# Transformer block: three attention head types, gated branches, output projection, gated MLP

A Trainium2 kernel in Tile, and a series of changes to it. Each change is traced through the code, then its result is given.

The kernel projects 256 rows of width 2048 through `w_in`, runs three groups of attention heads, gates and merges the branches into `m`, projects `m` through `w_out` onto the residual, and ends with a gated MLP. Operands are split into a high and a low F32R part, and `product` sums three matmuls of 128 partitions by 512 columns in a PSUM bank. `project_pair` handles two column blocks at once by a seven-product scheme over the chunks in `acts.wc`, and handles the other chunks plainly with `rest`. Each weight pair that `weights` or `parts` splits advances `split_count`, and `behind` hangs transposes, fetches and writes of the next operand on later counts. Tile orders reads and writes from program order, and `tc.keep_in_program_order` pins chosen loads and copies on their engine.

## The inputs

The reference program's inputs, by name, type and shape:

~~~text
x: float32 [1, 256, 2048]
g_mix: float32 [1, 2048]
w_in: float32 [1, 2048, 12288]
q_gain: float32 [1, 12, 128]
k_gain: float32 [1, 12, 128]
w_branch: float32 [1, 2048, 2048]
w_out: float32 [1, 2048, 2048]
g_ffn: float32 [1, 2048]
w_gu: float32 [1, 2048, 11264]
w_down: float32 [1, 5632, 2048]
rel_bias: float32 [32, 12]
~~~

## The kernel

This version passes the check below. Parts that the changes do not touch are left out, as marked.

~~~python
from contextlib import ExitStack
import numpy as np
import concourse.bass as bass
import concourse.tile as tile
from concourse import mybir
from concourse._compat import with_exitstack
F32 = mybir.dt.float32
F32R = mybir.dt.float32r
U16 = mybir.dt.uint16
AF = mybir.ActivationFunctionType
ALU = mybir.AluOpType
AX = mybir.AxisListType
PSUM = bass.MemoryType.PSUM
DRAM = bass.MemoryType.DRAM
P = 128
D = 2048
S = 256
NT = S // P
KT = D // P
HD = 128
H_A, H_B, H_C = 4, 6, 6
N_BRANCH = 3
NH = H_A + H_B + H_C
H_SOFT = H_B + H_C
D_FF = 5632
NF = D_FF // P
NB = 512
EPS = 1e-6
SCALE = HD ** -0.5
N_BUCKETS = 32
MAX_DISTANCE = 2048
NEG = -1e30
NDIST = 3 * P
PAR_AT = (0, KT, 2 * KT, 2 * KT + H_SOFT, 2 * KT + 2 * H_SOFT)
NPAR = PAR_AT[-1]
def distance_tables():
# ... lines 37 to 47 left out
    extra = np.concatenate([np.tile(causal, (H_B, 1)), np.tile(dilated, (H_C, 1))])
    return onehot, extra.astype(np.float32)
@with_exitstack
def hybrid_block(ctx: ExitStack, tc: tile.TileContext, x, rel_bias, w_in, w_branch, w_out, w_gu, w_down, xT, gains,
# ... lines 52 to 55 left out
    consts = ctx.enter_context(tc.tile_pool(name="consts", bufs=1))
    small = ctx.enter_context(tc.tile_pool(name="small", bufs=2))
    acc = ctx.enter_context(tc.tile_pool(name="acc", bufs=2, space=PSUM))
    tr = ctx.enter_context(tc.tile_pool(name="tr", bufs=2, space=PSUM))
    pat = ExitStack()
    att = pat.enter_context(tc.tile_pool(name="att", bufs=1, space=PSUM))
    dram = ctx.enter_context(tc.tile_pool(name="dram", bufs=1, space=DRAM))
    consts.tile([P, 344], F32, name="fill")
    par = consts.tile([P, NPAR], F32, name="par")
    nc.scalar.dma_start(par, gains)
    g1, g2, q_gain, k_gain = (par[:, a:b] for a, b in zip(PAR_AT, PAR_AT[1:]))
    ident = consts.tile([P, P], F32, name="ident")
# ... lines 68 to 70 left out
    def pool(stack, name, side, bufs=1):
        return stack.enter_context(tc.tile_pool(name=name, bufs=bufs, side=side, reuse_waits="tile"))
    h2_stack, ph1, pm, pgx = ExitStack(), ExitStack(), ExitStack(), ExitStack()
    LINE = 512
    pool(ctx, "rim", "right").tile([P, (LINE - 32) // 4], F32, name="rim")
# ... lines 76 to 79 left out
    def half_kb(dt=F32):
        return scratch.tile([P, NB], dt, name="sc")
    turn = ["ps", "qs"]
    def banks():
        turn.reverse()
        return [acc.tile([P, NB], F32, name=turn[1]) for _ in range(2)]
    def fetch(dst, src):
        tc.keep_in_program_order(nc.sync.dma_start(dst, src))
    def split(hi, lo, src, pin=False):
        for op in nc.scalar.copy(hi, src), nc.vector.tensor_sub(lo, src, hi.bitcast(F32)):
            if pin:
                tc.keep_in_program_order(op)
    def raw_weights(w, row0, c, col0):
        raw = wpool.tile([P, 2, NB], F32, name="w_raw", bufs=4)
        src = w[row0 + c * P: row0 + (c + 2) * P, col0: col0 + NB].rearrange("(k p) n -> p k n", p=P)
        return raw, nc.sync.dma_start(raw, src)
    split_count = [0]
    at_split = {}
    def after_split():
        split_count[0] += 1
        for step in at_split.pop(split_count[0], ()):
            step()
    def behind(n, step, *args):
        at_split.setdefault(n, []).append(lambda: step(*args))
    def weights(w, row0, k0, nk, col0):
        for c in range(k0, nk, 2):
            raw = raw_weights(w, row0, c, col0)[0]
            hi = wpool.tile([P, 2, NB], F32R, name="w_hi")
            lo = wpool.tile([P, 2, NB], F32R, name="w_lo")
            split(hi, lo, raw)
            after_split()
            for k in range(2):
                yield c + k, hi[:, k, :], lo[:, k, :]
    stages, slow_stages = [], []
    def advance(queue):
        while queue:
            try:
                next(queue[0])
                return
            except StopIteration:
                queue.pop(0)
    def finish_stages(queue):
        while queue:
            advance(queue)
    def project(acts, k0, w, row0, nk, col0, ps=None, done=0, upto=None):
        ps = ps or banks()
        for k, w_hi, w_lo in weights(w, row0, done, upto or nk, col0):
            if k:
                advance(stages)
            if k % 2 == 0 and k:
                advance(slow_stages)
            for t in range(NT):
                product(ps[t], *acts.plain(t, k0 + k), w_hi, w_lo, k == 0, k == nk - 1)
        return ps
    def by_turns(ps, w):
        return ps.rearrange("p (j l) -> p j l", l=2), w.rearrange("p (l j) -> p j l", l=2)
    def product(ps, ah, al, wh, wl, start=False, stop=False):
        how = dict(skip_group_check=True)
        (ps, wh), (_, wl) = by_turns(ps, wh), by_turns(ps, wl)
        nc.tensor.matmul(ps, ah, wh, start=start, stop=False, **how)
        nc.tensor.matmul(ps, ah, wl, start=False, stop=False, **how)
        nc.tensor.matmul(ps, al, wh, start=False, stop=stop, **how)
    def rsqrt_mean(dst, ss, n, cols, engine=nc.vector):
        v = small.tile([P, cols], F32, name=f"rs_v{cols}")
        engine.tensor_scalar(v, ss, 1.0 / n, EPS, op0=ALU.mult, op1=ALU.add)
        y = small.tile([P, cols], F32, name=f"rs_y{cols}")
        nc.scalar.activation(y, v, AF.Ln)
        nc.scalar.activation(y, y, AF.Exp, scale=-0.5)
        t = small.tile([P, cols], F32, name=f"rs_t{cols}")
        for it in range(2):
            engine.tensor_mul(t, y, y)
            engine.tensor_mul(t, t, v)
            engine.tensor_scalar(t, t, -0.5, 1.5, op0=ALU.mult, op1=ALU.add)
            engine.tensor_mul(dst if it else y, y, t)
    def transpose4(src):
        pt = tr.tile([P, 4, P], F32, name="tr")
        for i in range(4):
            nc.tensor.transpose(pt[:, i, :], src[:, i * P:(i + 1) * P], ident)
        return pt
    class Columns:
        def __init__(self, pl, name, nk):
            self.hi, self.lo = (pl.tile([P, nk, S], F32R, name=f"{name}_{n}") for n in ("hi", "lo"))
        def put(self, c, t, src, pin=False):
            k, q = slice(4 * c, 4 * c + 4), slice(t * P, (t + 1) * P)
            split(self.hi[:, k, q], self.lo[:, k, q], src, pin)
        def plain(self, t, k):
            return self.hi[:, k, t * P:(t + 1) * P], self.lo[:, k, t * P:(t + 1) * P]
    def sum_steps(t0, t1):
        a11, a12, a21, a22 = (a[:, 2 * kh:2 * kh + 2, :] for a in (t0, t1) for kh in range(2))
        yield nc.vector.tensor_sub(a22, a21, a22)
        yield nc.vector.tensor_sub(a21, a11, a21)
        yield nc.vector.tensor_sub(a11, a22, a11)
        yield nc.vector.tensor_add(a12, a12, a11)
    def sums(t0, t1):
        for _ in sum_steps(t0, t1):
            pass
    SUM_AT = {3: (1, 0), 5: (1, 1), 6: (0, 0), 7: (0, 1)}
    class Sums:
        def __init__(self, pl, name, wc, alloc=True):
            self.wc, self.name, self.s = wc, name, {}
            if alloc:
                for c in wc:
                    self.place(pl, c)
        def place(self, pl, c):
            self.s[c] = [pl.tile([P, 4, S], F32R, name=f"{self.name}_s{n}{c}") for n in ("hi", "lo")]
        def put_sums(self, c, t0, t1, whole=None):
            sums(t0, t1)
            if whole is not None:
                split(*self.s[c], whole)
            else:
                for t, a in enumerate((t0, t1)):
                    split(*[x[:, :, t * P:(t + 1) * P] for x in self.s[c]], a)
        def form(self, f, c, j):
            if f in SUM_AT:
                kh, t = SUM_AT[f]
                return [x[:, 2 * kh + j, t * P:(t + 1) * P] for x in self.s[c]]
            return self.plain(*{1: (0, 4 * c + j), 2: (0, 4 * c + 2 + j), 4: (1, 4 * c + 2 + j)}[f])
    class Chunks(Sums):
        def __init__(self, pl, name, n, wc, alloc=True):
            super().__init__(pl, name, wc, False)
            self.t = {}
            if alloc:
                for c in range(n):
                    self.place(pl, c)
        def place(self, pl, c):
            if c in self.wc:
                super().place(pl, c)
                self.t[c] = [[pl.tile(sh, F32R, name=f"{self.name}_{t}{n}{c}") for n in ("hi", "lo")]
                             for t, sh in enumerate(([P, 4, P], [P, 2, P]))]
            else:
                self.t[c] = [pl.tile([P, 4, S], F32R, name=f"{self.name}_{n}{c}") for n in ("hi", "lo")]
        def put(self, c, t, src, pin=False):
            if c in self.wc:
                split(*self.t[c][t], src[:, 2:4] if t else src, pin)
            else:
                split(*[x[:, :, t * P:(t + 1) * P] for x in self.t[c]], src, pin)
        def plain(self, t, k):
            c, i = k // 4, k % 4
            if c in self.wc:
                return [x[:, i - 2 if t else i] for x in self.t[c][t]]
            return [x[:, i, t * P:(t + 1) * P] for x in self.t[c]]
    class Both(Sums):
        def __init__(self, pl, cols, wc):
            super().__init__(pl, "b", wc)
            self.plain = cols.plain
    WC = (0, 1)
    quarters = [6]
    def load(w, k, col0, pl=None, pin=False, queue=None):
        raw = pl.tile([P, 2, NB], F32, name="g_raw", bufs=quarters[0] if pl is gx else 4) if pl else wpool.tile([P, 2, NB], F32, name="w_raw", bufs=4)
        (queue or (nc.sync.dma_start if w is w_down and not pin else fetch))(raw, w[k * P:(k + 2) * P, col0:col0 + NB].rearrange("(k p) n -> p k n", p=P))
        return raw
    def parts(src):
        hi = wpool.tile([P, 2, NB], F32R, name="w_hi")
        lo = wpool.tile([P, 2, NB], F32R, name="w_lo")
        split(hi, lo, src)
        advance(stages)
        in_pairs[0] += 1
        if in_pairs[0] % 2:
            advance(slow_stages)
        after_split()
        return hi, lo
    in_pairs = [0]
    def snapshot(ps):
        sb = half_kb()
        nc.scalar.copy(sb, ps)
        return sb
    def add_into(dsts, srcs):
        for d, a in zip(dsts, srcs):
            tc.keep_in_program_order(nc.vector.tensor_add(d, d, a))
    def quarter(acts, w, kh, col0):
        return [load(w, 4 * c + 2 * kh, col0, gx) for c in acts.wc]
    def by_dma(w, colA):
        return w is w_in or (w is w_gu and colA == 0)
    def begin_pair(acts, w, colA, colB, seed=False):
        b11, b12 = (quarter(acts, w, 0, col0) for col0 in (colA, colB))
        p11 = [parts(b) for b in b11]
        u = [gx.tile([P, 2, NB], F32, name="u") for _ in acts.wc]
        for a, b, d in zip(b11, b12, u):
            nc.vector.tensor_add(d, a, b)
        if by_dma(w, colA):
            for c, b in zip(acts.wc, b12):
                rows = w[(4 * c + 2) * P:(4 * c + 4) * P, colB:colB + NB].rearrange("(k p) n -> p k n", p=P)
                tc.keep_in_program_order(nc.gpsimd.dma_start(b, rows, accum_op=ALU.add))
        b21 = quarter(acts, w, 1, colA)
        return p11, b12, u, b21, [parts(b) for b in (u if seed else b21)], seed
    def project_pair(acts, w, colA, colB, begun=None, nxt=None):
        cols = (colA, colB)
        X, Y = banks()
        Z, V = others()
        def form(ps, f, srcs, start, stop, split=False):
            for i, c in enumerate(acts.wc):
                wh, wl = srcs[i] if split else parts(srcs[i])
                for j in range(2):
                    product(ps, *acts.form(f, c, j), wh[:, j], wl[:, j], start and i + j == 0,
                            stop and i + j == len(acts.wc))
        def rest(n, k, p0, p1, start=False, stop=False, raw=None):
            wh, wl = parts(raw or load(w, k, cols[n]))
            for t, ps in ((1, p1), (0, p0)):
                for j in range(2):
                    product(ps, *acts.plain(t, k + j), wh[:, j], wl[:, j], bool(start and t == 1 and j == 0), stop and j == 1)
        ks = [k for c in range(KT // 4) if c not in acts.wc for k in (4 * c, 4 * c + 2)]
        p11, b12, u, b21, second, seed = begun or begin_pair(acts, w, colA, colB)
        form(X, 1, p11, True, True, True)
        if seed:
            nc.scalar.copy(Y, X)
            form(Z, 5, second, True, True, True)
            nc.scalar.copy(V, Z)
            form(Y, 2, b21, False, False)
        else:
            s1 = snapshot(X)
            form(Y, 2, second, True, False, True)
            form(Z, 5, u, True, True)
            z5 = snapshot(Z)
        first = [load(w, k, cols[1]) for k in ks[:2]]
        b22 = quarter(acts, w, 1, colB)
        rest(1, ks[0], Z, V, start=not seed, raw=first[0])
        rest(1, ks[1], Z, V, raw=first[1])
        add_into(u, b22)
        form(X, 6, u, False, True)
        x2 = snapshot(X)
        middle = ks[2:1 + len(ks) // 2]
        for k in middle:
            rest(1, k, Z, V)
        if not by_dma(w, colA):
            add_into(b12, b22)
        form(X, 7, b12, False, True)
        x3 = snapshot(X)
        for k in ks[2 + len(middle):]:
            rest(1, k, Z, V, stop=k == ks[-1])
        if seed:
            nc.vector.tensor_sub(x3, V, x3)
            c22 = x3
        else:
            nc.vector.tensor_sub(z5, z5, x3)
            c22 = half_kb()
            nc.vector.tensor_add(c22, V, z5)
        form(Z, 3, b22, False, True)
        c12 = half_kb()
        nc.vector.tensor_sub(c12, Z, x2)
        for k in ks[:2]:
            rest(0, k, Y, X)
        add_into(u, b21)
        form(X, 4, u, False, False)
        for k in ks[2:]:
            rest(0, k, Y, X, stop=k == ks[-1])
        ahead = begin_pair(*nxt) if nxt else None
        c11 = Y
        if not seed:
            c11 = half_kb()
            nc.vector.tensor_add(c11, Y, s1)
        return (c11, X, c12, c22), ahead
    def idle(n):
        nothing = tr.tile([P, NB], F32, name="tr")
        ones = nc.const_aps.tensor(1.0, [P, NB], mybir.dt.bfloat16)
        for _ in range(n):
            tc.keep_in_program_order(nc.tensor.matmul(nothing, ones[:, :P], ones, start=True, stop=True))
    x1 = dram.tile([NT, P, D], F32, name="x1")
    p1 = pool(ph1, "p1", "left")
    o_raw = p1.tile([P, NH, S], F32, name="o_raw")
    h = Columns(ph, "h", KT)
    hs = Both(ph, h, WC)
    pa = pool(pat, "pa", "left", 2)
    def load_x(c, queue):
        xc = [half_kb() for _ in range(NT)]
        for t in range(NT):
            queue(xc[t], x[t * P:(t + 1) * P, c * NB:(c + 1) * NB])
        return xc
    def squares(xc, dst, c):
        for t in range(NT):
            nc.scalar.activation(half_kb(), xc[t], AF.Square, accum_out=dst[:, t, c:c + 1])
    ss1 = small.tile([P, NT, 4], F32, name="ss1", bufs=1)
    rstd = small.tile([P, NT], F32, name="rstd", bufs=1)
    gq = consts.tile([P, H_SOFT], F32, name="gq")
    V0 = 2 * NH * HD
    G0 = 3 * NH * HD + D + NB
    ONE_BY_ONE, BOTH = 4, 8
    x_raw = o_raw
    def fetch_x(k, n):
        fetch(x_raw[:, k:k + n, :], xT[:, k:k + n, :])
    def pairs_of_rows(k, col):
        return w_in[k * P:(k + 2) * P, col:col + NB].rearrange("(k p) n -> p k n", p=P)
    RAW = {(k, col): wpool.tile([P, 2, NB], F32, name="w_raw", bufs=4) for k in range(0, ONE_BY_ONE, 2) for col in (V0, G0)}
# ... lines 362 to 371 left out
    def x_high(k):
        nc.scalar.activation(h.hi[:, k, :], x_raw[:, k, :], AF.Copy, scale=g1[:, k:k + 1])
    def x_low(k):
        return nc.vector.scalar_tensor_tensor(h.lo[:, k, :], x_raw[:, k, :], g1[:, k:k + 1], h.hi[:, k, :].bitcast(F32),
                                       op0=ALU.mult, op1=ALU.subtract)
    first_banks = {V0: banks(), G0: banks()}
    how = dict(skip_group_check=True, stop=False)
    def first_products(col, k, hi, lo):
        for n, w in ((0, hi), (1, hi), (0, lo)):
            for t in range(NT):
                out, cols = by_turns(first_banks[col][t], w[:, k % 2])
                nc.tensor.matmul(out, h.plain(t, k)[n], cols, start=k + n == 0 and w is hi, **how)
    with tc.manual_schedule(engines={mybir.EngineType.PE, mybir.EngineType.DVE, mybir.EngineType.Activation}):
        for k in range(ONE_BY_ONE):
            if k % 2 == 0:
                words = {col: [wpool.tile([P, 2, NB], F32R, name=n) for n in ("w_hi", "w_lo")] for col in (V0, G0)}
# ... lines 388 to 399 left out
    def rest_of_x():
        for k in range(BOTH, KT):
            x_high(k)
            tc.keep_in_program_order(x_low(k))
            if k % 2 == 0:
                rows.append(load_x(len(rows), fetch))
            if k in (12, 13, 15):
                squares(rows[(12, 13, 15).index(k)], ss1, (12, 13, 15).index(k))
            yield
    def first_norm():
        for c in range(3, 4):
            squares(rows[c], ss1, c)
            yield
        sst = small.tile([P, NT], F32, name="sst", bufs=1)
        nc.vector.tensor_reduce(sst, ss1, op=ALU.add, axis=AX.X)
        rsqrt_mean(rstd, sst, D, NT, nc.gpsimd)
        yield
    def sums_of_h():
        chunks = [x_raw[:, 4 * c:4 * c + 4, :] for c in WC]
        def gain(c):
            tc.keep_in_program_order(nc.vector.tensor_mul(chunks[c], chunks[c],
                                                          g1[:, 4 * c:4 * c + 4, None].to_broadcast([P, 4, S])))
            return sum_steps(*(chunks[c][:, :, t * P:(t + 1) * P] for t in range(NT)))
        def put(n):
            split(*hs.s[WC[n]], chunks[n], True)
# ... lines 425 to 440 left out
    for k in range(ONE_BY_ONE, BOTH, 2):
# ... lines 442 to 444 left out
        for col in (V0, G0):
            raw = wpool.tile([P, 2, NB], F32, name="w_raw", bufs=4)
            fetch(raw, pairs_of_rows(k, col))
            hi, lo = (wpool.tile([P, 2, NB], F32R, name=n) for n in ("w_hi", "w_lo"))
# ... lines 449 to 460 left out
    def keep_before(blk, fill=0.0):
        nc.gpsimd.affine_select(out=blk, in_=blk, compare_op=ALU.is_gt, fill=fill, base=0,
                                pattern=[[0, 2], [1, P]], channel_multiplier=-1)
# ... lines 464 to 467 left out
    neg = pa.tile([P, 2 * P], F32R, name="neg", bufs=1)
    nc.scalar.copy(neg, signs[:, :2 * P])
    neg_after, neg_ones = neg[:, :P], neg[:, P:]
    vec = dram.tile([H_SOFT, NDIST], F32, name="vec")
    def parameters():
# ... lines 473 to 482 left out
        pb = tr.tile([P, 4 * P], F32, name="tr")
# ... lines 484 to 492 left out
    def backwards(a):
        return a[..., ::-1]
    W0, W1 = 2 * S, 2 * P
    def diag_blocks(a):
        return (a[:, 0:W0].rearrange("p (h q) -> p h q", h=2)[:, :, 0:P],
                a[:, W0:W0 + W1].rearrange("p (h q) -> p h q", h=2))
    def finish(h0, po):
        nc.scalar.copy(o_raw[:, h0:h0 + 2, :], po)
    def stick_breaking(hl, qT, kT, v):
        z = att.tile([P, 2 * NB], F32, name="att")
# ... lines 503 to 508 left out
        l = pa.tile([P, n], F32, name="p", bufs=1)
# ... lines 510 to 512 left out
        sp = pa.tile([P, n], F32, name="pT", bufs=1)
        sp_hi = pa.tile([P, n], F32R, name="sp_hi", bufs=1)
        lo = half_kb(F32R), pa.tile([P, W1], F32R, name="sp_lo", bufs=1)
# ... lines 516 to 528 left out
        c = att.tile([P, 2 * NB], F32, name="att")
# ... lines 530 to 539 left out
        po = tr.tile([P, 2, S], F32, name="tr")
# ... lines 541 to 546 left out
    def softmax_pair(h0, hl, qT, kT, v, bias):
        s = att.tile([P, 2 * NB], F32, name="att")
# ... lines 549 to 554 left out
        p = pa.tile([P, n], F32, name="p", bufs=1)
# ... lines 556 to 559 left out
        st = pa.tile([P, 3, 4], F32, name="sm_st")
# ... lines 561 to 572 left out
        pT2 = pa.tile([P, 6 * P], F32, name="pT", bufs=1)
        pTs = [pT2[:, :3 * P], pT2[:, 3 * P:]]
        for i in range(2):
            pt = tr.tile([P, 4 * P], F32, name="tr")
# ... lines 577 to 583 left out
        po = tr.tile([P, 2, S], F32, name="tr")
# ... lines 585 to 589 left out
    def turn_out(src, room):
        halves = room[:, NB:].bitcast(U16).rearrange("p (b n) -> p b n", b=2)
        tc.keep_in_program_order(nc.scalar.copy(halves, src.bitcast(U16).rearrange("p (n b) -> p b n", b=2)))
        turned = room[:, :NB].bitcast(U16).rearrange("p (k q) -> p k q", k=8)
        tc.keep_in_program_order(nc.scalar.dma_start_transpose(turned, halves.rearrange("p b n -> p (b n)")))
    def turn_in(room):
        words = room[:, NB:]
        turned = room[:, :NB].bitcast(U16).rearrange("p (b k q) -> p b k q", b=2, k=4)
        tc.keep_in_program_order(nc.scalar.copy(words.bitcast(U16).rearrange("p (k q b) -> p b k q", b=2, k=4), turned))
        return words.rearrange("p (k q) -> p k q", k=4)
    joined = []
    def rows_to_columns(g, sbs, dst):
        if g:
            ss = pa.tile([P, 4 * NT * 2], F32, name="ss", bufs=1)
# ... lines 604 to 611 left out
            rr = pa.tile([P, 4 * NT * 2], F32, name="rr", bufs=1)
            rsqrt_mean(rr, ss, HD, 4 * NT * 2)
            yield
        for i, sb in enumerate(sbs):
# ... lines 616 to 626 left out
            else:
                nc.scalar.copy(d, pt)
            joined.append(j)
        yield
    def until_joined(g):
        while len(joined) < 4 * (g + 1):
            yield
    def attention(g, qT, kT, v):
        biases = []
        if g:
            for hl in (0, 2):
                bias = pa.tile([P, 2, S], F32, name="bias")
                nc.sync.dma_start(bias, bass.AP(tensor=vec.tensor, offset=vec.offset + (4 * g - H_A + hl) * NDIST,
                                                  ap=[[1, P], [NDIST, 2], [1, S]]))
                biases.append(bias)
# ... lines 642 to 644 left out
            else:
                yield from stick_breaking(hl, qT, kT, v)
            yield
    gate_mem = dram.tile([3, 4, NT, P, NB], F32, name="gate_mem")
    def opened(gt, src, t):
        return nc.scalar.activation(gt, src, AF.Sigmoid, scale=rstd[:, t:t + 1])
    def keep_gate(c, b, srcs, late=(None, None)):
        for t in reversed(range(NT)):
            gt = kept[c, b][t] if (c, b) in kept else half_kb()
            def keep(t, gt):
                if (c, b) in unopened:
                    op = nc.scalar.copy(gt, srcs[t])
                else:
                    op = opened(gt, srcs[t], t)
                if late[t] is not None:
                    tc.keep_in_program_order(op)
                if (c, b) not in kept:
                    nc.gpsimd.dma_start(gate_mem[b, c, t], gt)
            if late[t] is None:
                keep(t, gt)
            else:
                behind(split_count[0] + late[t], keep, t, gt)
    heads = {}
    def keep_v(g, ps):
        heads["v", g] = v = pa.tile([P, NT, NB], F32, name="v")
        def scaled():
            while not in_pairs[0]:
                yield
            for t in range(NT):
                tc.keep_in_program_order(nc.scalar.activation(v[:, t, :], ps[t], AF.Copy, scale=rstd[:, t:t + 1]))
            yield
        if g:
            finish_stages([scaled()])
        else:
            stages.append(scaled())
    def attend(g):
        slow_stages.append(until_joined(g))
        slow_stages.append(attention(g, *heads["qk", g], heads["v", g]))
        slow_stages.append(mark(g))
    done = []
    def mark(g):
        done.append(g)
        return
        yield
    def finish_heads(g):
        while g not in done:
            advance(slow_stages)
    def keep_qk(g, q0, q1, k0, k1):
        sbs = []
        if not g:
            q_scale = small.tile([P, NT], F32, name="sst", bufs=1)
            nc.gpsimd.tensor_scalar(q_scale, rstd, SCALE, None, op0=ALU.mult)
        for t, (src, own) in enumerate(((q0, True), (q1, False), (k0, True), (k1, True))):
            sb = src if own else half_kb()
            nc.scalar.activation(sb, src, AF.Copy, scale=(rstd if g or t >= NT else q_scale)[:, t % NT:t % NT + 1])
            sbs.append(sb)
        heads["qk", g] = qkT = [pa.tile([P, 4, S], F32, name=f"{n}T") for n in "qk"]
        if g:
            stages.append(rows_to_columns(g, sbs, qkT))
        else:
            slow_stages.append(rows_to_columns(g, sbs, qkT))
            slow_stages.append(attention(g, *qkT, heads["v", g]))
            slow_stages.append(mark(g))
    chunks = [(c, b) for c in range(4) for b in range(3)]
    chunks = chunks[4:] + chunks[:4]
    unopened = chunks[:4]
    rooms = [o_raw[:, k:k + 4, :].rearrange("p k q -> p (k q)") for k in range(0, NH, 4)]
    def keep_in(rooms, first, second):
        kept[first], kept[second] = ([room[:, n:n + NB] for room in rooms] for n in (0, NB))
    kept = {}
    keep_in(rooms[:2], (0, 0), (0, 1))
    units = [("v", 0), ("gate", chunks[0]), ("qk", 0), ("qk", 1), ("vv", (1, 2)), ("qk", 2), ("qk", 3),
             ("vg", (3, chunks[1]))]
    units += [("gates", chunks[i:i + 2]) for i in range(2, len(chunks), 2)]
    def gate_col(c, b):
        return 3 * NH * HD + b * D + c * NB
    def pair_of(kind, what):
        if kind == "qk":
            return hs, w_in, what * NB, NH * HD + what * NB
        if kind == "gates":
            return hs, w_in, gate_col(*what[0]), gate_col(*what[1])
        if kind == "vv":
            return hs, w_in, V0 + what[0] * NB, V0 + what[1] * NB
        if kind == "vg":
            return hs, w_in, V0 + what[0] * NB, gate_col(*what[1])
    def in_turn():
        turn.reverse()
        return [acc.tile([P, NB], F32, name=turn[1]) for _ in range(2)]
    def beside():
        return [acc2.tile([P, NB], F32, name=n) for n in "zv"]
    def split_o(k):
        split(o.hi[:, k:k + 4, :], o.lo[:, k:k + 4, :], o_raw[:, k:k + 4, :], True)
    others = in_turn
    ahead = None
    for (kind, what), after in zip(units, units[1:] + [(None, None)]):
        if kind == "gates" and what[0] == chunks[6]:
            finish_stages(slow_stages)
            pat.close()
            acc2 = ctx.enter_context(tc.tile_pool(name="acc2", bufs=1, space=PSUM))
# ... lines 744 to 746 left out
            rooms[2:2] = [turned.tile([P, 2 * NB], F32, name="room") for _ in range(NT)]
# ... lines 748 to 755 left out
        else:
            ps = project(h, 0, w_in, 0, KT, V0 + what * NB if kind == "v" else gate_col(*what),
                         *((first_banks[V0 if kind == "v" else G0], BOTH) if what in (0, chunks[0]) else ()))
            ahead = begin_pair(*nxt) if nxt else None
        if kind != "v":
            finish_stages(stages)
        if kind == "v":
            keep_v(what, ps)
        elif kind == "vv":
            finish_heads(0)
            for i, g in enumerate(what):
                keep_v(g, ps[NT * i:NT * (i + 1)])
            attend(1)
        elif kind == "vg":
            finish_heads(1)
            keep_v(what[0], ps[:NT])
            keep_gate(*what[1], ps[NT:])
            attend(3)
        elif kind == "qk":
            if what == 3:
                finish_heads(1)
            keep_qk(what, *ps)
            if what == 2:
                attend(2)
        elif kind == "gate":
            keep_gate(*what, ps)
        else:
            keep_gate(*what[0], ps[:2], (1, None))
            keep_gate(*what[1], ps[2:], (3, 2))
    pgx.close()
    m = Columns(pool(pm, "pm", "right"), "m", KT)
    pair_stack = ExitStack()
    m_sums = Both(pool(pair_stack, "ms", "right"), m, (0,))
    gx = pool(pair_stack, "gx3", "right", 2)
    LAST_H = 2
    def into_m(c, t, room, words):
        words.append(turn_in(room))
        m.put(c, t, words[-1], True)
    def to_m(c, srcs, rooms, out_at, in_at):
        n, words = split_count[0], []
        for t in range(NT):
            behind(n + out_at[t], turn_out, srcs[t], rooms[t])
            behind(n + in_at[t], into_m, c, t, rooms[t], words)
        if c in m_sums.wc:
            behind(n + in_at[1] + 1, lambda: m_sums.put_sums(c, *words))
    def take_gate(gt, src):
        gt.append(half_kb())
        fetch(gt[-1], src)
    behind(split_count[0] + 1, split_o, 8)
    behind(split_count[0] + 3, split_o, 12)
    ahead_gates = {}
    for c in range(4):
        turning = [rooms[(NT * c + t) % len(rooms)] for t in range(NT)]
        ms = [room[:, :NB] for room in turning]
        for b, (k0, nk) in enumerate(((0, H_A), (H_A, H_B), (H_A + H_B, H_C))):
            gt = ahead_gates.pop((c, b), None) or list(kept.get((c, b), ()))
            for t in range(NT):
                if (c, b) in unopened:
                    behind(split_count[0] + 1 + t, lambda t, gt: tc.keep_in_program_order(opened(gt[t], gt[t], t)), t, gt)
                elif not gt:
                    behind(split_count[0] + 1 + t, take_gate, gt, gate_mem[b, c, t])
            after = (c, b + 1) if b + 1 < N_BRANCH else (c + 1, 0)
            if after in unopened:
                ahead_gates[after] = []
                for t in range(NT):
                    behind(split_count[0] + 1 + t, take_gate, ahead_gates[after], gate_mem[after[1], after[0], t])
            ps = project(o, k0, w_branch, k0 * P, nk, c * NB)
            if (c, b) == (3, 2):
                ahead = begin_pair(m_sums, w_out, 0, NB)
            for t in range(NT):
                if b == 0:
                    nc.vector.tensor_mul(ms[t], ps[t], gt[t])
                else:
                    nc.vector.tensor_mul(gt[t], ps[t], gt[t])
                    nc.vector.tensor_add(ms[t], ms[t], gt[t])
        if c == unopened[-1][0]:
            tc.keep_in_program_order(nc.scalar.preload_act_table_set("natural_log_exp_and_others"))
        to_m(c, ms, turning, *(((4, 7), (10, 12)) if c < 3 else ((3, 4), (8, 8))))
    def out_of_rows(src, rooms, pl, name, bufs):
        rooms.append(pl.tile([P, 2, NB], F32, name=name, bufs=bufs).rearrange("p k n -> p (k n)"))
        turn_out(src, rooms[-1])
    def into_h(c, t, rooms):
        words = turn_in(rooms[t])
        nc.vector.tensor_mul(words, words, g2[:, 4 * c:4 * c + 4, None].to_broadcast([P, 4, P]))
        h2.put(c, t, words)
    def next_h(c, xc):
        n, rooms = split_count[0], []
        out_at, in_at = ((1, 2), (5, 6)) if c < 1 else ((8, 10), (12, 14))
        for t in range(NT):
            behind(n + out_at[t], lambda t: out_of_rows(xc[t], rooms, gx, "g_raw", quarters[0]), t)
            behind(n + in_at[t], into_h, c, t, rooms)
        if c in WC:
            behind(n + in_at[1] + 1, lambda: h2.put_sums(c, *[r[:, NB:].rearrange("p (k q) -> p k q", k=4) for r in rooms]))
    def next_h_now(c, xc):
        for _ in range(4 - c):
            yield
        for t in range(NT):
            pt = transpose4(xc[t])
            hs = half_kb().rearrange("p (k q) -> p k q", k=4)
            nc.vector.tensor_mul(hs, pt, g2[:, 4 * c:4 * c + 4, None].to_broadcast([P, 4, P]))
            h2.put(c, t, hs)
            yield
    ss2 = small.tile([P, NT, 4], F32, name="ss2", bufs=1)
    def keep_x1(c, ps, xc):
        for t in range(NT):
            nc.vector.tensor_add(xc[t], ps[t], xc[t])
            behind(split_count[0] + (6, 9)[t], lambda t: tc.keep_in_program_order(
                nc.scalar.dma_start(x1[t, :, c * NB:(c + 1) * NB], xc[t])), t)
        squares(xc, ss2, c)
        if c < LAST_H:
            next_h(c, xc)
        else:
            stages.append(next_h_now(c, xc))
    def take_x(cs, at):
        xc = [[half_kb() for _ in range(NT)] for c in cs]
        for i, c in enumerate(cs):
            for t in range(NT):
                behind(split_count[0] + at + NT * i + t,
                       lambda i, c, t: fetch(xc[i][t], x[t * P:(t + 1) * P, c * NB:(c + 1) * NB]), i, c, t)
        return xc
    xc = take_x((0, 1), 6)
    ps, _ = project_pair(m_sums, w_out, 0, NB, ahead)
    pair_stack.close()
    ph1.close()
    pe = pool(ctx, "pe", "left")
    WD = (4, 6, 8)
    ORDER = [0, 1, 2, 4, 3, 6, 5, 8, 7, 9, 10]
    EARLY = 3
    a = Chunks(None, "a", NF // 4, WD, False)
    for e in ORDER[:EARLY]:
        a.place(pe, e)
    h2 = Chunks(pool(h2_stack, "h2p", "left"), "h", KT // 4, WC)
    gx = pool(h2_stack, "gx2", "left", 2)
    quarters[0] = 7
    for c in range(2):
        keep_x1(c, ps[NT * c:NT * (c + 1)], xc[c])
    for c in range(2, 4):
        xc, = take_x((c,), 1)
        ps = project(m, 0, w_out, 0, KT, c * NB)
        if c == 3:
            ahead = begin_pair(h2, w_gu, 0, D_FF)
        keep_x1(c, ps, xc)
    pm.close()
    pr = pool(ctx, "pr", "right")
    gd = pool(ctx, "gd", "right", 4)
    rstd2 = small.tile([P, NT], F32, name="rstd2", bufs=1)
    def second_norm():
        sst2 = small.tile([P, NT], F32, name="sst2", bufs=1)
        nc.vector.tensor_reduce(sst2, ss2, op=ALU.add, axis=AX.X)
        rsqrt_mean(rstd2, sst2, D, NT, nc.gpsimd)
        for _ in range(8):
            yield
        tc.keep_in_program_order(nc.scalar.preload_act_table_set("silu_and_others"))
        yield
    stages.append(second_norm())
    a_mem = dram.tile([NF // 4, P, 4, S], F32, name="a_mem")
    PAIR = 22
    def into_a(c, t, rooms):
        words = turn_in(rooms[t])
        if c < EARLY:
            behind(split_count[0] + (7, 10)[t], a.put, c, t, words, True)
        else:
            tc.keep_in_program_order(nc.scalar.dma_start(a_mem[c, :, :, t * P:(t + 1) * P], words))
    def to_a(c, srcs, out_at, in_at, room):
        n, rooms = split_count[0], []
        for t in range(NT):
            behind(n + out_at[t], lambda t: out_of_rows(srcs[t], rooms, *room(t)), t)
            behind(n + in_at[t], into_a, c, t, rooms)
# ... lines 924 to 938 left out
    def fetch_a(c):
        raw = pr.tile([P, 2, NB], F32, name="a_raw", bufs=2).rearrange("p k (j q) -> p (k j) q", j=2)
        nc.sync.dma_start(raw, a_mem[c])
        return raw
    def take_a(pl, c, raw):
        a.place(pl, c)
        if c in WD:
            t0, t1 = (raw[:, :, t * P:(t + 1) * P] for t in range(NT))
            a.put(c, 0, t0, True)
            a.put(c, 1, t1, True)
            a.put_sums(c, t0, t1, raw)
        else:
            split(*a.t[c], raw, True)
    h2_stack.close()
    pd = pool(ctx, "pd", "left")
    def take_rest():
        cs = ORDER[EARLY:-1]
        raws = [fetch_a(c) for c in cs[:2]]
        for i, (c, steps) in enumerate(zip(cs, (4, 6, 5, 6, 6, 6, 7, 7))):
            for _ in range(steps):
                yield
            take_a(pd, c, raws.pop(0))
            if i + 2 < len(cs):
                raws.append(fetch_a(cs[i + 2]))
    stages.append(take_rest())
    def more_sums(cs, rooms):
        raws = []
        for c in cs:
            raws.append(pr.tile([P, 2, NB], F32, name="a_raw", bufs=2).rearrange("p k (j q) -> p (k j) q", j=2))
            nc.gpsimd.dma_start(raws[-1], a_mem[c])
        yield
        for c, raw, e in zip(cs, raws, rooms):
            a.s[c] = [pe.tile([P, 4, S], F32R, name=f"a_{n}{e}") for n in ("hi", "lo")]
            a.put_sums(c, *(raw[:, :, t * P:(t + 1) * P] for t in range(NT)), raw)
            yield
    def down_pair(c0, mine, spare, queues, more=(), pace=(6, 1)):
# ... lines 975 to 978 left out
        begun = set()
        xc = {}
        def take_x1():
            for t in range(NT):
                for n in range(2):
                    xc[t, n] = half_kb()
                    fetch(xc[t, n], x1[t, :, c0 + n * NB:c0 + (n + 1) * NB])
                    yield
        x1_back = take_x1()
        def into(ps, lhs, wh, wl, last=False):
            for j in range(2):
                product(ps, *lhs(j), wh[:, j], wl[:, j], id(ps) not in begun, last and j == 1)
                begun.add(id(ps))
        def rest(c, n, kh, last=False):
            k = 4 * c + 2 * kh
            wh, wl = parts(load(w_down, k, c0 + n * NB))
            for t in range(NT):
                into(own[t, n], lambda j: a.plain(t, k + j), wh, wl, last)
        def form(ps, f, c, src, last=False):
            wh, wl = parts(src)
            into(ps, lambda j: a.form(f, c, j), wh, wl, last)
        def seven(c, f1, f5, f6, f7, last):
            def quarter(kh, n, aside=False):
                first = c0 == 0 and c == by_seven[0]
                return load(w_down, 4 * c + 2 * kh, c0 + n * NB, gd, first and not aside and kh > n,
                            nc.gpsimd.dma_start if first and aside else None)
            b11 = quarter(0, 0)
            form(f1, 1, c, b11, last)
            yield
            b12 = quarter(0, 1)
            u = gd.tile([P, 2, NB], F32, name="u", bufs=1)
            tc.keep_in_program_order(nc.vector.tensor_add(u, b11, b12))
            form(f5, 5, c, u, last)
            yield
            b22 = quarter(1, 1, True)
            nc.vector.tensor_add(u, u, b22)
            form(f6, 6, c, u, last)
            yield
            nc.vector.tensor_add(b12, b12, b22)
            form(f7, 7, c, b12, last)
            yield
            form(own[0, 1], 3, c, b22)
            yield
            b21 = quarter(1, 0)
            form(own[0, 0], 2, c, b21)
            yield
            nc.vector.tensor_add(u, u, b21)
            form(own[1, 0], 4, c, u)
            yield
        def combine(f1, f5, f6, f7):
            s1 = snapshot(f1)
            nc.vector.tensor_add(xc[0, 0], xc[0, 0], s1)
            nc.vector.tensor_add(s1, f6, s1)
            s3 = half_kb()
            nc.vector.tensor_add(s3, f7, s1)
            s5 = snapshot(f5)
            yield
            nc.vector.tensor_add(xc[1, 0], xc[1, 0], s3)
            nc.vector.tensor_sub(s1, s5, s1)
            nc.vector.tensor_add(xc[0, 1], xc[0, 1], s1)
            nc.vector.tensor_sub(s3, s5, s3)
            nc.vector.tensor_add(xc[1, 1], xc[1, 1], s3)
            yield
        def by_sevens():
            f = spare()
            for c in by_seven:
                yield from seven(c, *f, c == by_seven[-1])
            yield from combine(*f)
        sevens = by_sevens()
# ... lines 1048 to 1070 left out
    def in_acc():
        return banks() + banks()
    def elsewhere():
        return [acc2.tile([P, NB], F32, name=n) for n in "zv"] + [tr.tile([P, NB], F32, name="tr") for _ in range(2)]
    down_pair(0, in_acc, elsewhere, (nc.scalar, nc.gpsimd))
    down_pair(2 * NB, elsewhere, in_acc, (nc.scalar, nc.sync), (5, 7), (3, 2))
_INS = ["x", "rel_bias"]
_WEIGHTS = ["w_in", "w_branch", "w_out", "w_gu", "w_down"]
def kernel(**inputs):
# ... lines 1080 to 1092 left out
    for name, a in given.items():
        arrays[f"in_{name}"] = a
        args.append(nc.dram_tensor(f"in_{name}", a.shape, mybir.dt.from_np(a.dtype), kind="ExternalInput").ap())
    args.append(nc.dram_tensor("out_0", (1, S, D), F32, kind="ExternalOutput").ap())
# ... lines 1097 to 1101 left out
~~~

## The check

Each version is built for the chip and then run in the instruction-level simulator with its race detector on. The run must end, and the outputs must be finite and agree with the reference within bounds. A version can fail by a data race (a PSUM bank conflict among them), a semaphore race, a deadlock, NaN or inf, wrong values, a read of memory that it has not written, or a refusal by the build. The simulator fills memory that was never written with NaN and refuses most reads of bytes that still belong to an earlier tile. Tile gives a tile its slot at its first write; tiles of one tag take their slots in the order in which the code first writes them, while other ready work may be reordered; a deadlock over slots is found when the kernel is built.

## Change 1, to the kernel above

This one passes the check and is taken as given; some later changes start from it.

~~~diff
--- before.py
+++ after.py
@@ -19,7 +19,6 @@
 KT = D // P
 HD = 128
 H_A, H_B, H_C = 4, 6, 6
-N_BRANCH = 3
 NH = H_A + H_B + H_C
 H_SOFT = H_B + H_C
 D_FF = 5632
@@ -223,10 +222,9 @@
             super().__init__(pl, "b", wc)
             self.plain = cols.plain
     WC = (0, 1)
-    quarters = [6]
-    def load(w, k, col0, pl=None, pin=False, queue=None):
-        raw = pl.tile([P, 2, NB], F32, name="g_raw", bufs=quarters[0] if pl is gx else 4) if pl else wpool.tile([P, 2, NB], F32, name="w_raw", bufs=4)
-        (queue or (nc.sync.dma_start if w is w_down and not pin else fetch))(raw, w[k * P:(k + 2) * P, col0:col0 + NB].rearrange("(k p) n -> p k n", p=P))
+    def load(w, k, col0, pl=None, pin=False):
+        raw = pl.tile([P, 2, NB], F32, name="g_raw", bufs=6 if pl is gx else 4) if pl else wpool.tile([P, 2, NB], F32, name="w_raw", bufs=4)
+        (nc.sync.dma_start if w is w_down and not pin else fetch)(raw, w[k * P:(k + 2) * P, col0:col0 + NB].rearrange("(k p) n -> p k n", p=P))
         return raw
     def parts(src):
         hi = wpool.tile([P, 2, NB], F32R, name="w_hi")
@@ -648,30 +646,21 @@
     gate_mem = dram.tile([3, 4, NT, P, NB], F32, name="gate_mem")
     def opened(gt, src, t):
         return nc.scalar.activation(gt, src, AF.Sigmoid, scale=rstd[:, t:t + 1])
-    def keep_gate(c, b, srcs, late=(None, None)):
+    def keep_gate(c, b, srcs):
         for t in reversed(range(NT)):
             gt = kept[c, b][t] if (c, b) in kept else half_kb()
-            def keep(t, gt):
-                if (c, b) in unopened:
-                    op = nc.scalar.copy(gt, srcs[t])
-                else:
-                    op = opened(gt, srcs[t], t)
-                if late[t] is not None:
-                    tc.keep_in_program_order(op)
-                if (c, b) not in kept:
-                    nc.gpsimd.dma_start(gate_mem[b, c, t], gt)
-            if late[t] is None:
-                keep(t, gt)
+            if (c, b) in unopened:
+                nc.scalar.copy(gt, srcs[t])
             else:
-                behind(split_count[0] + late[t], keep, t, gt)
+                opened(gt, srcs[t], t)
+            if (c, b) not in kept:
+                nc.gpsimd.dma_start(gate_mem[b, c, t], gt)
     heads = {}
     def keep_v(g, ps):
         heads["v", g] = v = pa.tile([P, NT, NB], F32, name="v")
         def scaled():
-            while not in_pairs[0]:
-                yield
             for t in range(NT):
-                tc.keep_in_program_order(nc.scalar.activation(v[:, t, :], ps[t], AF.Copy, scale=rstd[:, t:t + 1]))
+                nc.scalar.activation(v[:, t, :], ps[t], AF.Copy, scale=rstd[:, t:t + 1])
             yield
         if g:
             finish_stages([scaled()])
@@ -707,7 +696,7 @@
             slow_stages.append(mark(g))
     chunks = [(c, b) for c in range(4) for b in range(3)]
     chunks = chunks[4:] + chunks[:4]
-    unopened = chunks[:4]
+    unopened = chunks[:2]
     rooms = [o_raw[:, k:k + 4, :].rearrange("p k q -> p (k q)") for k in range(0, NH, 4)]
     def keep_in(rooms, first, second):
         kept[first], kept[second] = ([room[:, n:n + NB] for room in rooms] for n in (0, NB))
@@ -780,8 +769,8 @@
         elif kind == "gate":
             keep_gate(*what, ps)
         else:
-            keep_gate(*what[0], ps[:2], (1, None))
-            keep_gate(*what[1], ps[2:], (3, 2))
+            keep_gate(*what[1], ps[2:])
+            keep_gate(*what[0], ps[:2])
     pgx.close()
     m = Columns(pool(pm, "pm", "right"), "m", KT)
     pair_stack = ExitStack()
@@ -814,14 +803,13 @@
                     behind(split_count[0] + 1 + t, lambda t, gt: tc.keep_in_program_order(opened(gt[t], gt[t], t)), t, gt)
                 elif not gt:
                     behind(split_count[0] + 1 + t, take_gate, gt, gate_mem[b, c, t])
-            after = (c, b + 1) if b + 1 < N_BRANCH else (c + 1, 0)
-            if after in unopened:
-                ahead_gates[after] = []
+            if (c, b + 1) in unopened:
+                ahead_gates[c, b + 1] = []
                 for t in range(NT):
-                    behind(split_count[0] + 1 + t, take_gate, ahead_gates[after], gate_mem[after[1], after[0], t])
+                    behind(split_count[0] + 1 + t, take_gate, ahead_gates[c, b + 1], gate_mem[b + 1, c, t])
             ps = project(o, k0, w_branch, k0 * P, nk, c * NB)
             if (c, b) == (3, 2):
-                ahead = begin_pair(m_sums, w_out, 0, NB)
+                ahead = begin_pair(m_sums, w_out, 0, NB, True)
             for t in range(NT):
                 if b == 0:
                     nc.vector.tensor_mul(ms[t], ps[t], gt[t])
@@ -840,9 +828,9 @@
         h2.put(c, t, words)
     def next_h(c, xc):
         n, rooms = split_count[0], []
-        out_at, in_at = ((1, 2), (5, 6)) if c < 1 else ((8, 10), (12, 14))
+        out_at, in_at = ((1, 3), (6, 8)) if c < 1 else ((4, 7), (9, 11))
         for t in range(NT):
-            behind(n + out_at[t], lambda t: out_of_rows(xc[t], rooms, gx, "g_raw", quarters[0]), t)
+            behind(n + out_at[t], lambda t: out_of_rows(xc[t], rooms, gx, "g_raw", 6), t)
             behind(n + in_at[t], into_h, c, t, rooms)
         if c in WC:
             behind(n + in_at[1] + 1, lambda: h2.put_sums(c, *[r[:, NB:].rearrange("p (k q) -> p k q", k=4) for r in rooms]))
@@ -886,7 +874,6 @@
         a.place(pe, e)
     h2 = Chunks(pool(h2_stack, "h2p", "left"), "h", KT // 4, WC)
     gx = pool(h2_stack, "gx2", "left", 2)
-    quarters[0] = 7
     for c in range(2):
         keep_x1(c, ps[NT * c:NT * (c + 1)], xc[c])
     for c in range(2, 4):
@@ -998,10 +985,8 @@
             wh, wl = parts(src)
             into(ps, lambda j: a.form(f, c, j), wh, wl, last)
         def seven(c, f1, f5, f6, f7, last):
-            def quarter(kh, n, aside=False):
-                first = c0 == 0 and c == by_seven[0]
-                return load(w_down, 4 * c + 2 * kh, c0 + n * NB, gd, first and not aside and kh > n,
-                            nc.gpsimd.dma_start if first and aside else None)
+            def quarter(kh, n, pin=False):
+                return load(w_down, 4 * c + 2 * kh, c0 + n * NB, gd, pin and c0 == 0 and c == by_seven[0])
             b11 = quarter(0, 0)
             form(f1, 1, c, b11, last)
             yield
@@ -1010,7 +995,7 @@
             tc.keep_in_program_order(nc.vector.tensor_add(u, b11, b12))
             form(f5, 5, c, u, last)
             yield
-            b22 = quarter(1, 1, True)
+            b22 = quarter(1, 1)
             nc.vector.tensor_add(u, u, b22)
             form(f6, 6, c, u, last)
             yield
@@ -1019,7 +1004,7 @@
             yield
             form(own[0, 1], 3, c, b22)
             yield
-            b21 = quarter(1, 0)
+            b21 = quarter(1, 0, True)
             form(own[0, 0], 2, c, b21)
             yield
             nc.vector.tensor_add(u, u, b21)
~~~

## Change 2, on top of change 1

~~~diff
--- before.py
+++ after.py
@@ -808,8 +808,6 @@
                 for t in range(NT):
                     behind(split_count[0] + 1 + t, take_gate, ahead_gates[c, b + 1], gate_mem[b + 1, c, t])
             ps = project(o, k0, w_branch, k0 * P, nk, c * NB)
-            if (c, b) == (3, 2):
-                ahead = begin_pair(m_sums, w_out, 0, NB, True)
             for t in range(NT):
                 if b == 0:
                     nc.vector.tensor_mul(ms[t], ps[t], gt[t])
@@ -818,7 +816,7 @@
                     nc.vector.tensor_add(ms[t], ms[t], gt[t])
         if c == unopened[-1][0]:
             tc.keep_in_program_order(nc.scalar.preload_act_table_set("natural_log_exp_and_others"))
-        to_m(c, ms, turning, *(((4, 7), (10, 12)) if c < 3 else ((3, 4), (8, 8))))
+        to_m(c, ms, turning, *(((4, 7), (10, 12)) if c < 3 else ((4, 5), (6, 6))))
     def out_of_rows(src, rooms, pl, name, bufs):
         rooms.append(pl.tile([P, 2, NB], F32, name=name, bufs=bufs).rearrange("p k n -> p (k n)"))
         turn_out(src, rooms[-1])
~~~

This change drops the early `begin_pair` for `w_out`, leaving `project_pair` to begin that pair itself, and moves the last chunk's `turn_out` and `into_m` steps. Two things are to be checked: whether `m.hi` and `m.lo` hold chunk 3 before `rest` reads it under the new split count, and whether the `half_kb` tiles `s1`, `z5` and `xc` get slots without a circular wait.

Let n be the split count when `to_m` runs for c = 3. `begin_pair` makes n+1 and n+2, and `form(Z, 5, u, True, True)` makes n+3. `rest` for k = 4 and 6 makes n+4 and n+5, `form(X, 6, u, False, True)` n+6, k = 8 and 10 n+7 and n+8, form 7 n+9, and k = 12 n+10. Chunk 2 of `m` is written at n+2 and n+4. Chunk 3 is turned out at n+4 and n+5 and written for both row tiles at n+6. Both stand before their readers at n+7 and n+10.

The first writes of `half_kb` tiles run `s1`, `z5`, one `xc`, `x2`, three `xc`, `x3`: eight live. Then `x3` is freed before `c22`, `z5` before `c12`, and `x2` before `c11`, so eight stays the peak. The kernel above, which passes the check, also leaves `seed` false here, and writes `c22` while `s1`, `z5`, `x2` and four `xc` are live. `scratch` therefore has at least eight slots, and no tile waits for a later one.

Verdict: it passes the check.

Result: the version passed the check.

## Change 3, on top of change 1

~~~diff
--- before.py
+++ after.py
@@ -818,7 +818,7 @@
                     nc.vector.tensor_add(ms[t], ms[t], gt[t])
         if c == unopened[-1][0]:
             tc.keep_in_program_order(nc.scalar.preload_act_table_set("natural_log_exp_and_others"))
-        to_m(c, ms, turning, *(((4, 7), (10, 12)) if c < 3 else ((3, 4), (8, 8))))
+        to_m(c, ms, turning, *(((4, 7), (10, 12)) if c < 3 else ((3, 4), (8, 9))))
     def out_of_rows(src, rooms, pl, name, bufs):
         rooms.append(pl.tile([P, 2, NB], F32, name=name, bufs=bufs).rearrange("p k n -> p (k n)"))
         turn_out(src, rooms[-1])
~~~

This change moves `into_m` for the second row tile of the last chunk from eight splits after `to_m` to nine. Two things are to be checked: whether the room of that row tile keeps its turned words until `turn_in` reads them, and whether `m.hi` and `m.lo` are written for both row tiles of chunk 3 before `rest(1, k, Z, V)` first reads them.

For c = 3, `turning` picks `rooms[(NT * c + t) % len(rooms)]`, and the loop over c ends there, so no later chunk takes these rooms. `turn_out` fills the second room at n+4, where n is the split count at `to_m`. `ph1.close()` stands after `project_pair`, which makes 17 splits past n. The turned words are still in place at n+9.

After n, the seeded pair splits form 2 at n+1, k = 4 and 6 at n+2 and n+3, form 6 at n+4, k = 8 and 10 at n+5 and n+6, and form 7 at n+7. `rest` for k = 12 calls `parts` at n+8, where `into_m` runs for t = 0 only. Its loop `for t, ps in ((1, p1), (0, p0))` then starts with t = 1, so `product` reads `m.hi[:, 12, 128:256]`. `into_m` for t = 1 runs at n+9, inside the next `rest`. No write of those bytes precedes the read in the code, so Tile orders none before it, and the matmul reads bytes `m.hi` has never held. A chip would multiply stale words.

Verdict: it reads memory that it has not written, or goes out of bounds.

Result: the version read memory that it had not written, or went out of bounds.

~~~text
RuntimeError: Attempt to read data for sbuf tensor m_hi_4829 (id: 950) accessed memory that's potentially conflicting with
  - h_lo_102 (line 160, id: 10)
~~~

## Change 4, to the kernel above

~~~diff
--- before.py
+++ after.py
@@ -297,15 +297,12 @@
         add_into(u, b22)
         form(X, 6, u, False, True)
         x2 = snapshot(X)
-        middle = ks[2:1 + len(ks) // 2]
-        for k in middle:
-            rest(1, k, Z, V)
+        rest(1, ks[2], Z, V)
         if not by_dma(w, colA):
             add_into(b12, b22)
         form(X, 7, b12, False, True)
         x3 = snapshot(X)
-        for k in ks[2 + len(middle):]:
-            rest(1, k, Z, V, stop=k == ks[-1])
+        rest(1, ks[3], Z, V, stop=True)
         if seed:
             nc.vector.tensor_sub(x3, V, x3)
             c22 = x3
~~~

This change replaces the two loops over the later entries of `ks` in `project_pair` with single `rest(1, ...)` calls for `ks[2]` and `ks[3]`. Two things are to be checked: whether the `behind` steps that fill `m` still run before the products that read it, and whether `Z` and `V` receive the products of every entry of `ks` for each `acts` passed in.

Let n be the split count when `to_m` runs for c = 3, after `begin_pair(m_sums, w_out, 0, NB)`. Now form 5 splits at n+1, k = 4 and 6 at n+2 and n+3, form 6 at n+4, k = 8 at n+5, form 7 at n+6, k = 10 at n+7, and form 3 at n+8. Chunk 2 of `m` is written at n and n+2, chunk 3 at n+8. Chunk 2 is first read at n+5, and chunk 3 is first read by `rest(0, k, Y, X)` for k = 12 at n+14. Every read of `m` follows its write.

`ks` skips the chunks in `acts.wc`. With `WC = (0, 1)` it is 8, 10, 12, 14, and `ks[2]` and `ks[3]` finish it. `m_sums` is built with `(0,)`, so there `ks` is 4, 6, 8, 10, 12, 14. `Z` and `V` receive k = 4, 6, 8 and 10, and no call adds 12 and 14. `c12` and `c22` thus lack 512 of the 2048 contraction rows. They are columns 512 to 1023 of the projection for both row tiles, and `keep_x1(1, ...)` adds them to the residual, so the output is wrong there.

Verdict: it gives wrong values.

Result: the version gave wrong values.

~~~text
output 0 (1, 256, 2048): relative error 3.285e-01 (under 2e-2 is asked for); farthest at (0, 151, 970): 26.418121337890625 for 0.963465690612793
~~~
